# A change to a kernel

A Trainium2 kernel in raw Bass. Each change is traced through the code before it is run; then its result is given, and at the end why.

## The inputs

From the reference program:

~~~python
D_MODEL = 1024
BATCH = 1
SEQ = 256
DEPTH = 2
DEC_BATCH = 8
DEC_SEQ = 1
PAST_LEN = 256
PAGE_SIZE = 128
F32 = jnp.float32
EPS = 1e-6
POOL_WIDTH = D_MODEL // 4
POOL_GROUPS = 4
POOL_GROUP_WIDTH = POOL_WIDTH // POOL_GROUPS
POOL_WINDOWS = (2, 4, 8, 16)
POOL_PREV = max(POOL_WINDOWS) - 1
DIFF_HEADS = 4
DIFF_HEAD_DIM = D_MODEL // 16
DIFF_V_DIM = 2 * DIFF_HEAD_DIM
QK_WIDTH = DIFF_HEADS * 2 * DIFF_HEAD_DIM
ATTN_WIDTH = DIFF_HEADS * DIFF_V_DIM
Q_BLOCK = 128
SSM_WIDTH = D_MODEL // 4
SSM_GROUP_CH = 16
SSM_GROUPS = SSM_WIDTH // SSM_GROUP_CH
SSM_STATE = 64
DT_MIN = 0.001
DT_MAX = 0.1
IN_WIDTH = POOL_WIDTH + 2 * QK_WIDTH + ATTN_WIDTH + SSM_WIDTH
MIX_WIDTH = POOL_WIDTH + ATTN_WIDTH + SSM_WIDTH
NUM_BUCKETS = 32
MAX_EXACT = NUM_BUCKETS // 2
MAX_DISTANCE = 128
N_EXPERTS = 64
TOP_K = 8
N_EXPERT_GROUPS = 8
TOPK_GROUPS = 4
D_EXPERT = D_MODEL // 4
D_SHARED = D_EXPERT
ROUTED_SCALE = 2.5
kernel_name = 'hybrid_pool_diffattn_s5_moe_step'
~~~

The reference program's inputs, by name, type and shape:

~~~text
x_prompt: float32 [1, 256, 1024]
x_sample: float32 [8, 1, 1024]
cache_k: float32 [21, 2, 128, 4, 128]
cache_v: float32 [21, 2, 128, 4, 128]
state_pool: float32 [8, 2, 15, 256]
state_ssm_re: float32 [8, 2, 16, 64]
state_ssm_im: float32 [8, 2, 16, 64]
page_table: int32 [8, 2]
c_prompt: float32 [1, 1024]
c_sample: float32 [8, 1024]
rel_bias: float32 [32, 4]
w_ada: float32 [2, 1024, 6144]
b_ada: float32 [2, 6144]
norm1_g: float32 [2, 1024]
norm2_g: float32 [2, 1024]
final_g: float32 [1024]
w_in: float32 [2, 1024, 2048]
w_out: float32 [2, 1024, 1024]
pool_w: float32 [2, 4, 64, 64]
pool_scale: float32 [2, 256]
lam_q1: float32 [2, 64]
lam_k1: float32 [2, 64]
lam_q2: float32 [2, 64]
lam_k2: float32 [2, 64]
subln_g: float32 [2, 128]
ssm_a_re: float32 [2, 16, 64]
ssm_a_im: float32 [2, 16, 64]
ssm_log_dt: float32 [2, 16]
ssm_b_re: float32 [2, 16, 64, 16]
ssm_b_im: float32 [2, 16, 64, 16]
ssm_c_re: float32 [2, 16, 16, 64]
ssm_c_im: float32 [2, 16, 16, 64]
ssm_d: float32 [2, 256]
glu_w: float32 [2, 256, 256]
glu_b: float32 [2, 256]
router_w: float32 [2, 1024, 64]
router_bias: float32 [2, 64]
exp_w_gate: float32 [2, 64, 1024, 256]
exp_w_up: float32 [2, 64, 1024, 256]
exp_w_down: float32 [2, 64, 256, 1024]
shared_w_gate: float32 [2, 1024, 256]
shared_w_up: float32 [2, 1024, 256]
shared_w_down: float32 [2, 256, 1024]
~~~

## The kernel

This version passes the check below. Parts that the changes do not touch are left out, as marked.

~~~python
import math
import numpy as np
import concourse.bass as bass
from concourse import mybir
F32 = mybir.dt.float32
I32 = mybir.dt.int32
U32 = mybir.dt.uint32
ACT = mybir.ActivationFunctionType
ALU = mybir.AluOpType
AX = mybir.AxisListType
P = 128
D = 1024
# ... lines 13 to 19 left out
POOL_W, HEADS, HD, VD = 256, 4, 64, 128
# ... lines 21 to 36 left out
ADA_SEGS, IN_SEGS, OUT_SEGS = 6 * D // 256, IN_W // 256, D // 256
WIDE_ADA, WIDE_IN = ADA_SEGS // 2, IN_SEGS // 2
ADA_FIRST = 4
ADA_IN = {ADA_FIRST: 5, ADA_FIRST + 1: 8, ADA_FIRST + 2: 11}
ADA_ATTN = ADA_FIRST + len(ADA_IN)
ADA_RING = ADA_ATTN + 1
ADA_LOAD = {ADA_FIRST: 1, ADA_FIRST + 1: 2, ADA_FIRST + 2: 3, ADA_FIRST + 3: 4}
WIDE_OUT = WIDE_IN + WIDE_ADA - ADA_RING
WIDE_SHARED = WIDE_OUT + 1
WIDE_FILLS = WIDE_SHARED + 1
NARROW_OUT = 2 * (ADA_RING - ADA_FIRST)
# ... lines 48 to 152 left out
def program(nc, a, out):
# ... lines 154 to 226 left out
    ps = keep(nc.psum_tensor("ps", [P, 8, 512], F32))
# ... lines 228 to 337 left out
    ada_loaded = [sig(f"ada_loaded{q}", 32) for q in range(ADA_FIRST)]
    x_part = sig("x_part", KD)
    ada_made = sig("ada_made", 12)
    ada_copied = sig("ada_copied", 12)
    ada_turned = sig("ada_turned", 12)
    ada_late = sig("ada_late", WIDE_ADA - ADA_FIRST)
# ... lines 344 to 377 left out
    pool_mixed = sig("pool_mixed", 2)
# ... lines 379 to 384 left out
    pool_sample, st_ready, y_ready, ssm_mixed, dec_scored, dec_max, comb_ready, w32_ready, o_ready, o_var, o_root = \
# ... lines 386 to 450 left out
    def modrow_at(q):
        if q < ADA_FIRST:
            return modrow[:, q % 2, :]
        return rowsP[:, 2 + q % 2, :] if q in ADA_IN else modrow_late[:, q % 4, :]
    def wide_at(layer, f):
        return wide_loaded[f % 2], 32 * (layer * (WIDE_FILLS // 2) + f // 2 + 1)
# ... lines 457 to 508 left out
    def _(sp):
# ... lines 510 to 515 left out
        def wait_wide(layer, f):
            if f < 2:
                sp.wait_ge(ada_made.sem, ada_made.by(layer, (2, 4)[f]))
            elif f < WIDE_IN + 2:
# ... lines 520 to 522 left out
        def wide_fill(layer, f):
            ada, win = a["w_ada"][layer], a["w_in"][layer]
            wait_wide(layer, f)
            for j in range(2):
                w, s = (win, ORDER[4 * f + 2 * j] // 2) if f < WIDE_IN else (ada, 2 * (f - WIDE_IN + ADA_RING) + j)
# ... lines 528 to 531 left out
        def narrow_ada(layer, q):
            if q > ADA_FIRST:
                sp.wait_ge(ada_made.sem, ada_made.by(layer, q))
            elif layer == 0:
# ... lines 536 to 548 left out
        for q in range(ADA_FIRST):
            early_ada(0, q)
        for layer in range(DEPTH):
            wout = a["w_out"][layer]
            for f in range(WIDE_OUT):
# ... lines 554 to 557 left out
                for q in range(ADA_FIRST, ADA_RING):
                    if ADA_LOAD[q] == f:
                        narrow_ada(layer, q)
            wait_wide(layer, WIDE_OUT)
            for j in range(2):
                sp.dma_start(seg(wide[:, WIDE_OUT % 2, 0])[:, 4 * j:4 * j + 4],
                             columns(wout, 0)[:, 4 * j:4 * j + 4]).then_inc(wide_loaded[WIDE_OUT % 2], 16)
# ... lines 565 to 573 left out
            def gate_up(n):
# ... lines 575 to 577 left out
                elif n == 1:
                    sp.wait_ge(ada_late.sem, ada_late.by(layer, WIDE_ADA - ADA_FIRST))
                    sp.wait_ge(ssm_mixed.sem, ssm_mixed.by(layer, 1))
                elif n == 2:
                    sp.wait_ge(out_first_used.sem, out_first_used.by(layer, 1))
                elif n == 3:
                    sp.wait_ge(hrows_stored.sem, hrows_stored.by(layer, 48))
                elif n == 4:
# ... lines 586 to 591 left out
            def down(n):
# ... lines 593 to 595 left out
                elif n == 1:
                    sp.wait_ge(out_made.sem, out_made.by(layer, KD))
                elif n == 2:
                    sp.wait_ge(sh_down.sem, sh_down.by(layer, KD))
                elif n == 3:
# ... lines 601 to 621 left out
            if layer + 1 < DEPTH:
                for q in range(ADA_FIRST):
# ... lines 624 to 642 left out
    def _(pool):
# ... lines 644 to 667 left out
        for layer in range(DEPTH):
# ... lines 669 to 675 left out
            pool.wait_ge(ada_made.sem, ada_made.by(layer, ADA_FIRST))
# ... lines 677 to 788 left out
    def _(pe):
# ... lines 790 to 824 left out
        def ada(layer, q, bank):
            if q < ADA_FIRST:
                pe.wait_ge(ada_loaded[q].sem, ada_loaded[q].by(layer, 32))
                w = early_at(layer, q)
            elif q < ADA_RING:
                for j in range(2):
                    pe.wait_ge(*narrow_at(layer, 2 * (q - ADA_FIRST) + j))
                w = narrow
            else:
                f = q - ADA_RING + WIDE_IN
                pe.wait_ge(*wide_at(layer, f))
                w = wide[:, f % 2]
            seg = w.rearrange("p j (k n) -> p k j n", k=KD)
            for n in range(KD // 4):
                for g in range(4):
                    ins = mm(ps[32 * g:32 * g + 32, bank, :], condT[:, 2 * g + n, :], seg[:, 2 * g + n],
                             start=n == 0, stop=n == KD // 4 - 1, skip_group_check=True, tile_position=(0, 32 * g))
            ins.then_inc(ada_made.sem, 1)
        def ada_turn(layer, q, bank, first):
            pe.wait_ge(ada_copied.sem, ada_copied.by(layer, q + 1))
            rows_ = modrow_at(q)
            for j in range(4):
                ins = mm(ps[:, bank, first + NC * j:first + NC * j + NC], rows_[:, P * j:P * j + P], cst[:, K_SUM:K_SUM + NC],
                         start=True, stop=True)
            ins.then_inc(ada_turned.sem, 1)
        def ada_early(layer):
            for q in range(ADA_FIRST):
                if q >= 2:
                    pe.wait_ge(ada_copied.sem, ada_copied.by(layer, q - 1))
                ada(layer, q, q % 2)
                if q >= 1:
                    ada_turn(layer, q - 1, 2, 4 * NC * (q - 1))
                if (layer, q) == (0, 1):
                    turn_mid(0, 7)
            ada_turn(layer, ADA_FIRST - 1, 2, 4 * NC * (ADA_FIRST - 1))
# ... lines 860 to 876 left out
        for layer in range(DEPTH):
            def W(s, k=1):
                pe.wait_ge(s.sem, s.by(layer, k))
# ... lines 880 to 910 left out
            def mix_pool(c):
# ... lines 912 to 915 left out
                else:
                    W(pool_mixed, c)
# ... lines 918 to 926 left out
            for i, c in enumerate(ORDER):
                f = i // 4
                if i % 4 == 0:
                    pe.wait_ge(*wide_at(layer, f))
# ... lines 931 to 939 left out
                for q in ADA_IN:
                    if i == ADA_IN[q]:
                        if q > ADA_FIRST:
                            W(ada_late, q - ADA_FIRST)
                        ada(layer, q, 5)
                    elif i == ADA_IN[q] + 1:
                        ada_turn(layer, q, 5, 0)
                if i == 1:
                    W(crow_ready)
                    for r in range(2):
                        for t in range(2):
                            ins = turn(ps[:, 6, P * (2 * r + t):P * (2 * r + t) + P], crow2[:, r, t, :], P)
                    ins.then_inc(c_turned.sem, 1)
                    W(bpad_ready)
                    for r in range(2):
                        for t in range(2):
                            ins = turn(ps[:, 7, P * (2 * r + t):P * (2 * r + t) + P],
                                       bpad[:, r, 4 * t:4 * t + 4].rearrange("p k h c -> p (k h c)"), P)
                    ins.then_inc(b_turned.sem, 1)
                elif i == 2:
                    W(proj_copied, 2)
                    W(cb_copied, 2)
                    drive(0)
                elif i == 4:
                    drive(1)
                elif i == 5:
                    read_out(0)
                    if layer == 0:
                        turn_late(0)
                elif i == 8:
                    drive(2)
                elif i == 9:
                    mix_pool(0)
                elif i == 10:
                    read_out(1)
                    mix_pool(1)
                elif i == 12:
                    drive(3)
                    W(pool_mixed, 2)
                    W(proj_copied, 12)
                    turn_rows(C_K, 0, 7)
                elif i == 13:
                    W(ada_late, len(ADA_IN))
                    read_out(2)
                    W(rows_out, 1)
                    turn_rows(C_K, 1, 7)
            W(proj_copied, PROJ)
            turn_samples(C_Q, HEADS, 0)
            W(rows_out, 2)
            turn_rows(C_V, 0, 7)
            turn_rows(C_V, 1, 1)
            read_out(3)
            W(rows_out, 3)
            turn_samples(C_K, HEADS, 0)
            W(bu_used, SC // 2)
            W(rows_out, 4)
            turn_samples(C_V, HEADS, 7)
            W(rows_out, 5)
            turn_samples(C_POOL, 2, 1)
            W(rows_out, 6)
            for c in range(2):
                ins = turn(ps[0:PREV, 0, P * c:P * c + P], projT[:, c, NP_ - PREV:NP_], P)
            ins.then_inc(rows_made.sem, 1)
            W(st_ready)
            turn(ps[0:2 * SC, 6, 0:P], stF[:, :, :].rearrange("p a b -> p (a b)"), P)
            turn(ps[:, 6, P:2 * P], stS[:, :, :, :].rearrange("p a b c -> p (a b c)"), P).then_inc(st_turned.sem, 1)
            for b in range(NS):
                if b == 6:
                    W(st_copied)
                    warm(6, 2)
                if b >= 2:
                    W(dec_products, b - 1)
                mm(ps[:, 2 + b % 2, :], selb[:, b, :], rowsS[:, 0:512], start=True, stop=True)\
                    .then_inc(q_spread.sem, 1)
                if b == 1:
                    W(gelu_ready)
                    for c in range(2):
                        for k in range(2):
                            ins = mm(ps[:, 4 + c, 0:T], gluw[:, k, P * c:P * c + P], zv[:, k, :], start=k == 0, stop=k == 1)
                    ins.then_inc(glu_made.sem, 1)
                elif b == 2:
                    W(rows_out, 9)
                    ada(layer, ADA_ATTN, 0)
                elif b == 3:
                    ada(layer, ADA_ATTN + 1, 1)
                elif b == 4:
                    W(glu_gate)
# ... lines 1027 to 1033 stand in the diff
            mm(ps[0:ROWS, 6, PAST:PAST + 1], prodm[:, :, :, :].rearrange("p a b c -> p (a b c)"), ones[:, 0:1],
               start=True, stop=True).then_inc(dec_turned.sem, 1)
            def scores(n):
                h, i = n // 2, n % 2
                keys = P * (i + 1)
                if n >= 2:
                    W(biased_ready, n - 1)
                for m in range(2):
                    rows_ = slice(HD * m, HD * m + HD)
                    ins = mm(ps[:, 2 - 2 * i + m, 0:keys], projT[rows_, C_Q + h, P * i:P * i + P],
                             projT[rows_, C_K + h, 0:keys], start=True, stop=True, skip_group_check=True)
                ins.then_inc(scored.sem, 1)
            W(dec_products, NS)
            scores(0)
            W(ada_copied, ADA_ATTN + 2)
            scores(1)
            W(ada_late, len(ADA_IN) + 1)
# ... lines 1051 to 1062 stand in the diff
                for g in range(PAGES):
                    ins = mm(ps[32 * j:32 * j + 32, 5, :], w32[:, g, b, :], vpages[b][:, g, :], start=b < 4 and g == 0,
                             stop=j > 0 and b >= 4 and g == PAGES - 1, skip_group_check=True, tile_position=(0, 32 * j))
                if b == NS - 1:
# ... lines 1067 to 1076 stand in the diff
                w = (wide[:, WIDE_OUT % 2, 0] if s == 0 else narrow[:, (s - 1) % 2]).rearrange("p (k n) -> p k n", k=KD)
                for k in ks:
                    if c == 0 and k in out_order[4:]:
                        W(attn_mixed, k - 1)
                    ins = mm(ps[:, OUT_BANK[c % 4], 0:T], w[:, k, P * (c % 2):P * (c % 2) + P], mixT[:, k, :],
                             start=k == out_order[0], stop=k == out_order[-1])
                    if (c, k) == (2, out_order[4]):
                        ins.then_inc(out_first_used.sem, 1)
# ... lines 1085 to 1093 stand in the diff
                mm(ps[:, 4, P:NP_], rowsP[:, 3, P * h:P * h + P], sbuf_wT[:, h % 2, 1, P:NP_],
# ... lines 1095 to 1131 stand in the diff
                ins = mm(ps[32 * h:32 * h + 32, 4, 0:T], ones[:, 0:32], osq[:, h, :], start=True, stop=True,
                         skip_group_check=True, tile_position=(0, 32 * h))
            ins.then_inc(o_sums.sem, 1)
            W(biased_ready, 2 * HEADS)
            pe.wait_ge(*narrow_at(layer, NARROW_OUT))
            for c in range(2, 4):
                out_part(c, out_order[:4])
            W(o_root)
            for h in range(HEADS):
                mm(ps[:, SPREAD_BANK[h], 0:T], ones[32 * h:32 * h + 1, :], oroot[32 * h:32 * h + 1, :], start=True, stop=True,
                   skip_group_check=True, tile_position=(32 * h, 0)).then_inc(o_spread.sem, 1)
            for c in range(4):
                out_part(c, out_order[4:]).then_inc(out_made.sem, 1)
            for c in range(4, KD):
                if c % 2 == 0:
                    pe.wait_ge(*narrow_at(layer, NARROW_OUT + c // 2 - 1))
                W(out_added, c - 3)
                out_part(c, out_order).then_inc(out_made.sem, 1)
            sum_squares(4, squares_2, layer, sumsq.sem)
            warm(7, 6)
            for k in range(KD):
                W(h_ready, KD + 1 + k)
                ins = mm(ps[0:NE, 5, 0:T], rw[:, k, :], hT[:, k, :], start=k == 0, stop=k == KD - 1)
                if k == 0:
                    ins.then_inc(out_last_used.sem, 1)
            ins.then_inc(logits.sem, 1)
            for t in range(3):
                n = P if t < 2 else NS
                for g in range(2):
                    if 2 * t + g >= 2:
                        W(htok_copied, 2 * t + g - 1)
                    for k in range(4):
                        ins = turn(ps[0:n, (4, 7)[g], P * k:P * k + P], hT[:, 4 * g + k, P * t:P * t + n], P)
                    ins.then_inc(htok_made.sem, 1)
                if t == 0:
                    W(scores_sig)
                    for u in range(3):
                        m = P if u < 2 else NS
                        ins = times_one(ps[0:m, 6, NE * u:NE * u + NE], scT[:, P * u:P * u + m], NE)
                    ins.then_inc(scores_turned.sem, 1)
            pe.wait_ge(*wide_at(layer, WIDE_SHARED))
            for f in range(4):
                w = wide[:, 1, f // 2].rearrange("p (k n) -> p k n", k=KD)
                for k in range(KD):
                    ins = mm(ps[:, f, 0:T], w[:, k, P * (f % 2):P * (f % 2) + P], hT[:, k, :], start=k == 0, stop=k == KD - 1)
                if f in (1, 3):
                    ins.then_inc(sh_made.sem, 1)
                if f == 0:
                    W(chosen_ready)
                    before = cst[:, K_BEFORE:K_BEFORE + P]
                    for t in range(4):
                        dst = ps[:, 6, NE * t:NE * t + NE]
                        for u in range(min(t, 2) + 1):
                            ins = mm(dst, before if u == t else ones, chosen[:, u, :], start=u == 0, stop=u == t, skip_group_check=True)
                        if t == 3:
                            ins = mm(dst, ones[0:NS, :], chosen[0:NS, 2, :], start=False, stop=True, skip_group_check=True)
                    ins.then_inc(places_made.sem, 1)
            for t in range(3):
                n = P if t < 2 else NS
                W(picks_ready, t + 1)
                for k in range(TOPK):
                    ins = mm(ps[:, 6, 256:256 + BLOCKS], pick_a[t % 2][0:n, k, :], pick_b[0:n, t, k, :],
                             start=t + k == 0, stop=(t, k) == (2, TOPK - 1), skip_group_check=True)
                ins.then_inc(table_made.sem, 1)
            W(sh_act)
            pe.wait_ge(*narrow_at(layer, NARROW_SHARED))
            w = narrow[:, 1].rearrange("p (k n) -> p k n", k=2)
            W(htok_copied, 6)
            for c in range(KD):
                if c >= 3:
                    W(sh_copied, c - 2)
                for k in range(2):
                    ins = mm(ps[:, (4, 5, 7)[c % 3], 0:T], w[:, k, P * c:P * c + P], act_sh[:, k, :], start=k == 0, stop=k == 1)
                ins.then_inc(sh_down.sem, 1)
            def turn_x(n):
                pe.wait_ge(*gathered_at(layer, n))
                if n >= 2:
                    W(x_copied, n - 1)
                for k in range(4):
                    ins = turn(ps[:, n % 2, P * k:P * k + P], xg[n % NX][:, P * k:P * k + P], P)
# ... lines 1212 to 1283 left out
    def _(se):
# ... lines 1285 to 1298 left out
        def ada_copy(layer, q, bank):
            se.wait_ge(ada_made.sem, ada_made.by(layer, q + 1))
            if q >= ADA_ATTN:
                se.wait_ge(ada_turned.sem, ada_turned.by(layer, q - 3))
            elif q >= 2:
                se.wait_ge(ada_turned.sem, ada_turned.by(layer, q - 1))
            act_(modrow_at(q), ps[:, bank, :], ACT.Copy).then_inc(ada_copied.sem, 1)
# ... lines 1306 to 1326 left out
        def shift(layer, first, c0):
            for k in range(KD):
                se.wait_ge(h_scaled.sem, h_scaled.by(layer, first + k + 1))
                act_(hT[:, k, 0:NP_], hT[:, k, 0:NP_], ACT.Identity, bias=modT[:, c0 + k, 0:1]).then_inc(h_ready.sem, 1)
        def sines(layer, p):
            se.wait_ge(angle_ready.sem, angle_ready.by(layer, 2 + p))
            a0, a1 = ang[:, 2 * (p % 2)], ang[:, 2 * (p % 2) + 1]
            act_(sinT[:, 2 * p:2 * p + 2, :], a0, ACT.Sin)
            chain(act_(a1, a0, ACT.Abs))
            act_(cosT[:, 2 * p:2 * p + 2, :], a1, ACT.Sin, bias=quarter, scale=-1.0).then_inc(sines_ready.sem, 1)
        square(x_part, squares_1, 0)
        prepare_exp(0)
        prepare_more(0)
        prepare_sin(0)
        se.wait_ge(var_ready.sem, var_ready.by(0, 1))
        root()
        se.wait_ge(skew_moved, 16)
        se.wait_ge(start_vector, 2)
        for q in range(ADA_FIRST):
            ada_copy(0, q, q % 2)
        sines(0, 0)
        for layer in range(DEPTH):
            def W(s, k=1):
                se.wait_ge(s.sem, s.by(layer, k))
            def ada_columns(q, bank, first):
                W(ada_turned, q + 1)
                act_(modT[:, 4 * q:4 * q + 4, :], ps[:, bank, first:first + 4 * NC].rearrange("p (a b) -> p a b", b=NC),
                     ACT.Copy).then_inc(ada_late.sem, 1)
            if layer > 0:
                W(var_ready, 1)
                root()
            shift(layer, 0, 0)
            rows_to = [(rowsP[:, 0, :], ps[:, 7, :]), (rowsP[:, 1, :], ps[:, 7, :]), (rowsS[:, 0:512], ps[0:NS, 0, :]),
                       (rowsP[:, 2, :], ps[:, 7, :]), (rowsP[:, 3, :], ps[:, 1, :]), (rowsS[:, 512:1024], ps[0:NS, 0, :]),
                       (rowsS[:, 1024:1536], ps[0:NS, 7, :]), (rowsS[:, 1536:1792], ps[0:NS, 1, 0:256]),
                       (poolrow[:, :], ps[0:PREV, 0, 0:256])]
            def copy_rows(n):
                W(rows_made, n + 1)
                act_(rows_to[n][0], rows_to[n][1], ACT.Copy).then_inc(rows_out.sem, 1)
            for i, c in enumerate(ORDER):
                W(proj_made, i + 1)
                act_(projT[:, c, :], ps[:, i % 2, 0:T], ACT.Copy).then_inc(proj_copied.sem, 1)
                for q in ADA_IN:
                    if i == ADA_IN[q]:
                        ada_copy(layer, q, 5)
                    elif i == ADA_IN[q] + 1:
                        ada_columns(q, 5, 0)
                if layer > 0 and i == 0:
                    sines(layer, 0)
                if i == 2:
                    sines(layer, 1)
                if i == 1:
                    W(b_turned)
                    act_(bbT[:, :, :, :].rearrange("p a b c -> p (a b c)"), ps[:, 7, :], ACT.Copy).then_inc(cb_copied.sem, 1)
                elif i == 7:
                    sines(layer, 2)
                    if layer == 0:
                        prepare_lam(0)
                elif i in (9, 10):
                    n = i - 9
                    W(pool_made, n + 1)
                    act_(mixT[:, n, :], ps[:, 7, 0:T], ACT.Copy, scale=pT[:, R_PS + n:R_PS + n + 1]).then_inc(pool_mixed.sem, 1)
                elif i == 12:
                    sines(layer, 3)
                    se.wait_ge(cache_stored, layer + 1)
                    copy_rows(0)
                elif i == 13:
                    copy_rows(1)
            for n in range(2, 9):
                copy_rows(n)
            W(st_turned)
            act_(strow[0:2 * SC, 0, :], ps[0:2 * SC, 6, 0:P], ACT.Copy)
            act_(strow[:, 1, :], ps[:, 6, P:2 * P], ACT.Copy).then_inc(st_copied.sem, 1)
            W(y_ready)
            act_(zv, yv, ACT.Gelu_apprx_tanh).then_inc(gelu_ready.sem, 1)
            W(glu_made)
            for c in range(2):
                ins = act_(gv[:, c, :], ps[:, 4 + c, 0:T], ACT.Sigmoid, bias=pT[:, R_GB + c:R_GB + c + 1])
            ins.then_inc(glu_gate.sem, 1)
            ada_copy(layer, ADA_ATTN, 0)
# ... lines 1407 to 1413 stand in the diff
            ada_columns(ADA_ATTN + 1, 4, 256)
            ada_columns(ADA_ATTN + 2, 5, 0)
            def exps(n):
                keys = P * (n % 2 + 1)
                W(negmax, n + 1)
                for m in range(2):
                    ins = act_(sbuf_p[:, n % 2, m, 0:keys], sbuf_s[:, n % 2, m, 0:keys], ACT.Exp,
                               bias=sm[:, 12 + 2 * (n % 2) + m:13 + 2 * (n % 2) + m],
                               accum_out=sm[:, 16 + 2 * (n % 2) + m:17 + 2 * (n % 2) + m])
                ins.then_inc(probs.sem, 1)
            def turned(n):
                h, i = n // 2, n % 2
                W(w_turned, n + 1)
                if h >= 2:
                    W(pv_made, h - 1)
                act_(sbuf_wT[:, h % 2, 0:i + 1, P * i:P * i + P],
                     ps[:, 6, 0:P * (i + 1)].rearrange("p (t q) -> p t q", t=i + 1), ACT.Copy)\
# ... lines 1431 to 1438 stand in the diff
            def square_values(h):
                W(pv_copied, h + 1)
                if h == 0:
                    W(dec_pv, 4)
                act_(osq[:, h, 0:NP_], oT[:, h, 0:NP_], ACT.Square)
            for n in range(2 * HEADS):
# ... lines 1445 to 1458 stand in the diff
            square_values(HEADS - 1)
            W(o_ready)
            act_(osq[:, :, NP_:T], oT[:, :, NP_:T], ACT.Square).then_inc(o_squared.sem, 1)
            W(o_var)
            act_(oroot, oroot, ACT.Sqrt).then_inc(o_sd.sem, 1)
            W(pool_prompt)
            for k in range(KD):
                W(out_added, k + 1)
                act_(hT[:, k, :], xT[:, k, :], ACT.Square).then_inc(squares_2.sem, 1)
            W(ssm_mixed)
            W(var_ready, 2)
            root()
            shift(layer, KD, 24)
            def copy_x(n):
                W(x_turned, n + 1)
                if n == 0:
                    W(table_made, 3)
                elif n >= 2:
                    W(gu_made, n - 1)
                act_(xTs[n % 2][:, :, :].rearrange("p k r -> p (k r)"), ps[:, n % 2, :], ACT.Copy).then_inc(x_copied.sem, 1)
            W(logits)
            act_(scT, ps[0:NE, 5, 0:T], ACT.Sigmoid).then_inc(scores_sig.sem, 1)
            for t in range(3):
                n = P if t < 2 else NS
                for g in range(2):
                    W(htok_made, 2 * t + g + 1)
                    act_(htok[0:n, t, :].rearrange("p (k q) -> p q k", k=KD)[:, 64 * g:64 * g + 64, :],
                         ps[0:n, (4, 7)[g], :].rearrange("p (q k) -> p q k", k=KD), ACT.Copy).then_inc(htok_copied.sem, 1)
            W(sh_made, 1)
            act_(act_sh[:, :, :], ps[:, 0:2, 0:T], ACT.Silu).then_inc(sh_silu.sem, 1)
            se.wait_ge(cache_stored, layer + 2)
            for c in range(KD):
                W(sh_down, c + 1)
                bank = (4, 5, 7)[c % 3]
                act_(shared_p[:, c, :], ps[:, bank, 0:NP_], ACT.Copy, scale=modT[:, 40 + c, 0:1])
                act_(shared_s[:, c, :], ps[:, bank, NP_:T], ACT.Copy).then_inc(sh_copied.sem, 1)
            copy_x(0)
            W(spare_ready)
            for n in range(NSTEP):
                W(gu_made, n + 1)
                act_(silu[:, n % 2, :], ps[:, 2 + n % 2, 0:128], ACT.Silu).then_inc(silu_ready.sem, 1)
                if n == 0:
                    copy_x(1)
                if n + 2 < NSTEP:
                    copy_x(n + 2)
                if layer + 1 < DEPTH and n == PREP_STEP + 2:
                    prepare_exp(layer + 1)
                elif layer + 1 < DEPTH and n == PREP_STEP + 4:
                    prepare_more(layer + 1)
                    prepare_sin(layer + 1)
                elif layer + 1 < DEPTH and n == PREP_STEP + 9:
                    prepare_lam(layer + 1)
            if layer + 1 < DEPTH:
                for q in range(ADA_FIRST):
                    ada_copy(layer + 1, q, q % 2)
            square(x_part, squares_1, layer + 1)
        se.wait_ge(var_ready.sem, var_ready.by(DEPTH, 1))
        act_(rstd[:, :], rstd[:, :], ACT.Sqrt).then_inc(sd_ready.sem, 1)
        yrows = projT[:, :, :].rearrange("p a b -> p (a b)")[:, 0:3 * D].rearrange("p (a b) -> p a b", a=3)
        for t in range(3):
            n = P if t < 2 else NS
            se.wait_ge(last["turned"], t + 1)
            for g in range(2):
                act_(yrows[0:n, t, 512 * g:512 * g + 512], ps[0:n, 1 + 2 * t + g, :], ACT.Copy).then_inc(last["copied"], 1)
    @block.vector
    def _(dve):
        v = nc.vector
        ts, tt, stt, cp = v.tensor_scalar, v.tensor_tensor, v.scalar_tensor_tensor, v.tensor_copy
        chain = Links(dve, vlink)
        v.memset(sm[:, 0:1], math.pi / 2)
        dve.wait_ge(start_loaded, 16 * 8)
        cp(relbw[:, :, :], relb[:, :].unsqueeze(2).to_broadcast([32, HEADS, P]))
        for m in range(2):
            ins = cp(relbs[:, :, :, m], relb[:, :].unsqueeze(1).to_broadcast([32, NS, HEADS]))
        ins.then_inc(start_vector, 1)
        for k in range(KD):
            dve.wait_ge(start_ready, k + 1)
            cp(xT[:, k, :], ps[:, k % 4, 0:T]).then_inc(x_part.sem, 1)
        dve.wait_ge(start_ready, KD + HEADS + 1)
        dve.wait_ge(start_copied_a, HEADS)
# ... lines 1539 to 1560 left out
        S = lambda n: sp_[:, n, :]
# ... lines 1562 to 1639 left out
        def modulate(layer):
            dve.wait_ge(ada_turned.sem, ada_turned.by(layer, ADA_FIRST))
# ... lines 1642 to 1671 left out
        for layer in range(DEPTH):
            def W(s, k=1):
                dve.wait_ge(s.sem, s.by(layer, k))
# ... lines 1675 to 1788 left out
            for b in range(NS):
# ... lines 1790 to 1800 left out
                if b == 3:
                    W(glu_gate)
                    tt(mixT[:, 6:8, :], zv, gv, ALU.mult).then_inc(ssm_mixed.sem, 1)
# ... lines 1804 to 1820 left out
            ins.then_inc(w32_ready.sem, 1)
            for n in range(2 * HEADS):
# ... lines 1823 to 1825 left out
                if n == 6:
# ... lines 1827 to 1829 left out
                    ins.then_inc(o_ready.sem, 1)
            W(ada_late, 2 + HEADS)
# ... lines 1832 to 1839 left out
            W(o_ready)
# ... lines 1841 to 1865 left out
            W(ada_late, WIDE_ADA - ADA_FIRST)
# ... lines 1867 to 1971 left out
            for n in range(NSTEP):
# ... lines 1973 to 1985 left out
                elif layer + 1 < DEPTH and n == PREP_STEP + 3:
                    prepare_angle(layer + 1)
                elif layer + 1 < DEPTH and n == PREP_STEP + 5:
                    prepare_mid(layer + 1)
                elif layer + 1 < DEPTH and n == PREP_STEP + 7:
                    prepare_bc(layer + 1)
                elif layer + 1 < DEPTH and n == PREP_STEP + 8:
                    prepare_late(layer + 1)
                elif layer + 1 < DEPTH and n == PREP_STEP + 10:
# ... lines 1995 to 2051 left out
~~~

## The check

Each version is built for the chip and then run in the instruction-level simulator with its race detector on. The run must end, and the outputs must be finite and agree with the reference within bounds. A version can fail by a data race, a semaphore race, a deadlock, NaN or inf, wrong values, a read of memory that it has not written, or a refusal by the build. The simulator fills memory that was never written with NaN and refuses most reads of bytes that still belong to an earlier tile.

## Change 1, to the kernel above

~~~diff
--- before.py
+++ after.py
@@ -1027,7 +1027,6 @@
                     ada_turn(layer, ADA_ATTN, 4, 256)
                 elif b == 5:
                     ada(layer, ADA_ATTN + 2, 5)
-            ada(layer, ADA_ATTN + 3, 7)
             pe.wait_ge(dec_scored.sem, dec_scored.by(layer, 1))
             for g in range(PAGES):
                 times_one(ps[0:ROWS, 6, P * g:P * g + P], decS[:, g, :], P)
@@ -1051,12 +1050,10 @@
             ada_turn(layer, ADA_ATTN + 1, 4, 256)
             ada_turn(layer, ADA_ATTN + 2, 5, 0)
             W(comb_ready)
-            W(ada_copied, ADA_ATTN + 4)
             for g in range(PAGES):
                 mm(ps[:, 7, 32 * g:32 * g + 32], pe64[:, P * g:P * g + P], comb[:, :], start=True, stop=True)
             mm(ps[0:NS, 7, 64:96], aps[:, :], comb[:, :], start=True, stop=True).then_inc(dec_weights.sem, 1)
-            W(w32_ready)
-            W(ada_late, len(ADA_IN) + 3)
+            scores(2)
             def decode_values(b):
                 j = b % 4
                 pe.wait_ge(v_loaded[j].sem, v_loaded[j].by(layer, 32 * (b // 4 + 1)))
@@ -1067,10 +1064,6 @@
                     ins = mm(ps[0:32, 5, :], wself[:, :], rowsS[:, 1024:1536], start=False, stop=True, skip_group_check=True,
                              tile_position=(0, 0))
                 ins.then_inc(dec_pv.sem, 1)
-            for b in range(4):
-                decode_values(b)
-            ada(layer, WIDE_ADA - 1, 4)
-            ada_turn(layer, WIDE_ADA - 2, 7, 0)
             out_order = [0, 1, 6, 7, 2, 3, 4, 5]
             def out_part(c, ks):
                 s = c // 2
@@ -1085,9 +1078,7 @@
                 return ins
             def prompt_values(h):
                 W(w_copied, 2 * h + 2)
-                if h == 0:
-                    W(ada_copied, WIDE_ADA)
-                else:
+                if h >= 1:
                     W(pv_copied, h)
                 mm(ps[:, 4, 0:NP_], rowsP[:, 2, P * h:P * h + P], sbuf_wT[:, h % 2, 0, :],
                    start=True, stop=False)
@@ -1095,37 +1086,49 @@
                    start=False, stop=True).then_inc(pv_made.sem, 1)
             for n in range(2 * HEADS):
                 h, i = n // 2, n % 2
-                if n + 2 < 2 * HEADS:
+                if n >= 1 and n + 2 < 2 * HEADS:
                     scores(n + 2)
                 if i == 0 and h >= 1:
                     prompt_values(h - 1)
-                if n == 2:
-                    W(ada_late, WIDE_ADA - ADA_FIRST - 1)
-                    ada_turn(layer, WIDE_ADA - 1, 7, 256)
-                elif n == 2 * HEADS - 2:
-                    W(pool_mixed, 2)
-                    W(ssm_mixed)
-                    W(ada_late, WIDE_ADA - ADA_FIRST)
-                    pe.wait_ge(*wide_at(layer, WIDE_OUT))
-                    out_part(1, out_order[:4])
-                elif n == 2 * HEADS - 1:
-                    W(o_ready)
-                    out_part(0, out_order[:4])
                 if n >= 1:
                     W(w_copied, n)
                 W(w_ready, n + 1)
                 for t in range(i + 1):
                     ins = turn(ps[:, 6, P * t:P * t + P], sbuf_w[:, n % 2, P * t:P * t + P], P)
                 ins.then_inc(w_turned.sem, 1)
-                if n == 1:
+                if n == 0:
+                    W(w32_ready)
+                    W(ada_late, len(ADA_IN) + 3)
+                    for b in range(4):
+                        decode_values(b)
+                elif n == 1:
+                    ada(layer, WIDE_ADA - 2, 7)
+                elif n == 2:
+                    W(ada_copied, WIDE_ADA - 1)
+                    ada(layer, WIDE_ADA - 1, 7)
+                elif n == 3:
                     for b in range(4, NS):
                         decode_values(b)
+                elif n == 4:
+                    W(ada_copied, WIDE_ADA)
+                    ada_turn(layer, WIDE_ADA - 2, 7, 0)
+                    ada_turn(layer, WIDE_ADA - 1, 7, 64)
+                elif n == 6:
+                    W(pool_mixed, 2)
+                    W(ssm_mixed)
+                    W(ada_late, WIDE_ADA - ADA_FIRST)
+                    pe.wait_ge(*wide_at(layer, WIDE_OUT))
+                    out_part(1, out_order[:2])
+                elif n == 7:
+                    out_part(1, out_order[2:4])
                 elif n == 5:
                     pe.wait_ge(dec_o_copied.sem, dec_o_copied.by(layer, 1))
                     for k in range(HEADS):
                         ins = mm(ps[:, 5, 32 * k:32 * k + 32], od[:, P * k:P * k + P], cst[:, K_SUM:K_SUM + 32], start=True, stop=True)
                     ins.then_inc(dec_o_turned.sem, 1)
             prompt_values(HEADS - 1)
+            W(o_ready)
+            out_part(0, out_order[:4])
             W(pv_copied, HEADS)
             W(o_squared)
             for h in range(HEADS):
@@ -1407,7 +1410,6 @@
             ada_copy(layer, ADA_ATTN + 1, 1)
             ada_columns(ADA_ATTN, 4, 256)
             ada_copy(layer, ADA_ATTN + 2, 5)
-            ada_copy(layer, ADA_ATTN + 3, 7)
             W(dec_max)
             act_(pe64[:, :], pe64[:, :], ACT.Exp, bias=sm[0:ROWS, 9:10], accum_out=sm[0:ROWS, 10:11])\
                 .then_inc(dec_exp.sem, 1)
@@ -1431,8 +1433,6 @@
                     .then_inc(w_copied.sem, 1)
             exps(0)
             exps(1)
-            ada_copy(layer, WIDE_ADA - 1, 4)
-            ada_columns(WIDE_ADA - 2, 7, 0)
             def copy_values(h):
                 W(pv_made, h + 1)
                 act_(oT[:, h, 0:NP_], ps[:, 4, 0:NP_], ACT.Copy).then_inc(pv_copied.sem, 1)
@@ -1445,14 +1445,18 @@
                 h = n // 2
                 if n % 2 == 0 and h >= 1:
                     copy_values(h - 1)
-                if n == 2:
-                    ada_columns(WIDE_ADA - 1, 7, 256)
                 turned(n)
                 if n + 2 < 2 * HEADS:
                     exps(n + 2)
                 if n % 2 == 0 and h >= 1:
                     square_values(h - 1)
-                if n == 3:
+                if n == 1:
+                    ada_copy(layer, WIDE_ADA - 2, 7)
+                elif n == 2:
+                    ada_copy(layer, WIDE_ADA - 1, 7)
+                elif n == 4:
+                    ada_columns(WIDE_ADA - 2, 7, 0)
+                    ada_columns(WIDE_ADA - 1, 7, 64)
                     W(dec_pv, NS)
                     act_(od, ps[:, 5, :], ACT.Copy).then_inc(dec_o_copied.sem, 1)
             copy_values(HEADS - 1)
~~~

### Trace

1. The diff, in order.
- PE: `ada(layer, ADA_ATTN + 3, 7)` leaves the point before the decode scores (bank 7, `ada_made`).
- PE: `W(ada_copied, ADA_ATTN + 4)` before the bank 7 decode weights goes. `scores(2)` replaces `W(w32_ready)` and the `ada_late` wait.
- PE: the block with `decode_values(0..3)`, `ada(layer, WIDE_ADA - 1, 4)` and `ada_turn(layer, WIDE_ADA - 2, 7, 0)` goes.
- PE: `prompt_values(0)` loses `W(ada_copied, WIDE_ADA)` (bank 4).
- PE loop: late ada work, decode values and out parts are placed after the turn of each n. Both late turns go to bank 7 at columns 0 and 64. `W(o_ready)` with `out_part(0, ...)` moves past the loop.
- ACT: copies of q 10 and 11 move to n == 1 and n == 2 and read bank 7. Columns of both, and the `od` copy, move to n == 4.

2. Constants. `IN_W` is 2048, so `IN_SEGS` = 8, `WIDE_IN` = 4, `WIDE_ADA` = 12. `ADA_ATTN` = 7, `ADA_RING` = 8, `WIDE_OUT` = 8. Hence q = 10 uses fill f = 6 and wide slot 0, and q = 11 uses f = 7 and slot 1. `modrow_late[:, q % 4]` gives 7→3, 8→0, 9→1, 10→2, 11→3. `ada_late` counts q 4 to 11 as 1 to 8.

3. Does the decode weight write to bank 7 lose a guard? The removed wait protected the ada(10) data, which is no longer there. The earlier users of bank 7 are row copies, covered by `W(rows_out, 9)` at b == 2. Closed.

4. Can `scores(2)` deadlock before `w32_ready`? It waits `biased_ready` 1, which needs `scored` 1, issued earlier. If DVE handles w32 first, it needs `dec_weights`, also issued before. The `ada_turned` 9 and 10 that ACT needs before `exps(0)` are issued earlier as well. Banks 2 and 3 are released by `biased_ready` 1. In the loop, n = 0 skips scores, n = 1 issues scores(3), n = 5 issues scores(7): each is issued once.

5. Bank 5 at n = 0: `W(ada_late, len(ADA_IN) + 3)` is 6, so the columns of q = 9 have been read before decode values start there. b = 4..7 accumulate at n = 3, with no other bank 5 write between. ACT reads at its n = 4 after `W(dec_pv, NS)`, and PE n = 5 waits `dec_o_copied`. Closed.

6. Bank 4 for `prompt_values(0)` at n = 2: its last use is the turn of q = 8 at column 256, read before `ada_late` 5. The wait for 6 at n = 0 covers it, and ada(11) no longer uses bank 4. Closed.

7. Bank 7 for ada(10) at n = 1: the decode weights were consumed before `w32_ready`, awaited at n = 0 (that DVE consumer is left out, its final increment is printed). ACT n = 1 copies after `ada_made` 11. PE n = 2 waits `ada_copied` 11, then writes ada(11) into bank 7. ACT n = 2 copies it after `ada_made` 12. PE n = 4 waits `ada_copied` 12. Row slot 3 is reused for q = 11 after `ada_turned` 8, so q = 7 has been turned. Data flow closes.

8. Deadlock around n = 1..5. ACT n = 1 needs `w_turned` 2 and `negmax` 4 (scores(3), PE n = 1). ACT n = 2 needs `pv_made` 1, `w_turned` 3, `negmax` 5 and `dec_pv` 4, all issued by PE n = 2 before its wait or without it. PE's wait for `ada_copied` 11 depends only on ACT n = 1. ACT n = 4 needs `w_turned` 5, `negmax` 7 (scores(6), PE n = 4) and `ada_turned` 11 and 12, issued by PE n = 4. PE n = 5 then needs `dec_o_copied`. No cycle.

9. Late turns at n = 4 on PE:
`ada_turn(layer, WIDE_ADA - 2, 7, 0)` then `ada_turn(layer, WIDE_ADA - 1, 7, 64)`.
The first ends with `ada_turned` reaching 11. The second begins with `pe.wait_ge(ada_copied.sem, ...q + 1)`, that is 12, already met. It then writes bank 7 from column 64 and raises 12.
Do the columns overlap? The definition of `NC` is left out. With one prompt condition plus eight samples it would be 9, so 36 columns, below 64. The bytes are then disjoint.

10. The reader: ACT n == 4, `ada_columns(WIDE_ADA - 2, 7, 0)` does `W(ada_turned, q + 1)` with q = 10, thus 11, and reads bank 7 on all partitions. Does anything order this read with the PE write of q = 11 in the same bank? Before it ACT has waited for `w_turned` 5, `negmax` 7, `pv_made` 2 and `ada_turned` 11. Each comes from PE work issued before the second turn. In the other direction, the PE wait before the second turn is `ada_copied` 12, raised at ACT n = 2, before the read. So neither precedes the other. The old code had `W(ada_late, WIDE_ADA - ADA_FIRST - 1)`, that is `ada_late` 7, before the second turn, and that wait goes with the removed block.

11. Do disjoint columns excuse it? The Trainium skill's page on PSUM says that two engines in the same bank and quadrant collide even at different addresses, TensorE write against ScalarE read included, and asks for semaphore guards by bank. Both accesses cover all four quadrants. ACT usually has `exps(6)` and a square to do first, which makes actual overlap unlikely in time, but no semaphore enforces that.

12. Remaining places. `out_part(1, ...)` in two pieces starts at k = `out_order[0]` and continues without start. It waits `pool_mixed`, `ssm_mixed`, `ada_late` 8 and wide fill 8, whose slot 0 is freed by ada(10) at n = 1 (the exact fill wait is left out). `out_part(0, ...)` still follows `W(o_ready)`, which needs only PE n = 5. `OUT_BANK` is left out.

13. Weighing: queues progress and values flow correctly. The fault that stands is the unordered bank 7 pair, the PE write for q = 11 against the ACT read for q = 10. The forecast is a data race reported as a PSUM bank conflict. The remaining doubt is whether the detector judges by bank or by bytes.

Verdict before the run: it fails with a data race (chance of passing: 27 in 100).

### Result

The version failed with a data race.

~~~text
PsumBankConflict: PSUM bank conflict (core 0): Activation READ(ps) and the earlier PE WRITE(ps) both use PSUM bank 7, partitions 0-31, and nothing orders them: the earlier instruction is PE instruction #480 and engine Activation is only synchronized with PE instructions through #476.
Prior Instruction I-4347 :  PE Matmult out=[dt.float32@ps_set+3675:[[4096, 128], [1, 9]]] in=[dt.float32@cst_set+1676:[[1708, 128], [1, 9]], dt.float32@modrow_late_49_set+1920:[[2048, 128], [1, 128]]] start_tensor_calc=True stop_tensor_calc=True tile_size=(128, 128) tile_position=(0, 0)  update:S[ada_turned]++1
Current Instruction I-12206 : ACT Activation wait:S[ada_turned]>=11 out=[dt.float32@modT_set+360:[[432, 128], [1, 36]]] in=[dt.float32@ps_set+3584:[[4096, 128], [1, 36]], 0, 1, 0] func=ActivationFunctionType.Copy  update:S[ada_late]++1
~~~

## Trying a fix

Step 10 found this fault. PE instruction #480 is the q = 11 turn at column 64; the Activation read at column 0 waits for `ada_turned` 11, which covers PE only through #476. The second turn needs the dropped `ada_late` 7 wait directly before it.

~~~diff
--- before.py
+++ after.py
@@ -1113,4 +1113,5 @@
                     W(ada_copied, WIDE_ADA)
                     ada_turn(layer, WIDE_ADA - 2, 7, 0)
+                    W(ada_late, WIDE_ADA - ADA_FIRST - 1)
                     ada_turn(layer, WIDE_ADA - 1, 7, 64)
                 elif n == 6:
~~~

`ada_late` 7 is raised by the q = 10 column read itself, so the second turn follows it. The wait closes no cycle: `scores(6)`, `prompt_values(1)`, the turn of n = 4 and the first late turn are all issued before it, and ACT needs nothing later from PE to reach that read. The remaining risk is a hidden fault in the left-out fill waits, `OUT_BANK` or the DVE loop; passing is likelier than not. Chance of passing: 80 in 100.

The patched version passed the check.

The run confirms that the added wait for `ada_late` 7 clears the bank 7 conflict and leads to no deadlock; it was not run on a chip. Instruction #480 is the fourth and last matmul of the q = 11 turn, at columns 91 to 99; the turn as a whole begins at column 64. The patch cures the fault and keeps the change's order. PE now stands at n == 4 until ACT has read the columns of q = 10. The second turn, with its wait, could instead open n == 5, ahead of the wait on `dec_o_copied`; no run tested that.

## Why change 1 failed

The deciding rule is bank rather than address: a TensorE write and a ScalarE read of one bank and quadrant need an order between them even at disjoint columns. It stands in the Trainium skill's PSUM page, which measured such a pair raising `PSUM_COLLISION`, so a chip would be harmed whenever the two overlap in time; this kernel on a chip is not run. Before the change, `W(ada_late, WIDE_ADA - ADA_FIRST - 1)` protected these lines.

The trace in hindsight. The forecast was right. Steps 10 and 11 decided it, and both hold: the first found the missing order, the second supplied the bank rule.

Step 9 supposed nine columns per matmul without the definition of `NC`; the message's access patterns confirm it. The result also settles step 13's doubt: the checker judges by bank. The patched version bears out that the dropped wait was the missing guard.

Step 11's "unlikely in time" is a guess that no run shows. Step 12's claim that `o_ready` needs only PE n = 5 rests on left-out vector lines, and its fill wait (on the sync queue) and the contents of `OUT_BANK` are left out too; step 7 leans on a left-out consumer. The patched version passed with these places untouched.

To carry over. When two TensorE results are packed into one PSUM bank and a wait between them is dropped, check that the read of the first and the write of the second are still ordered one way or the other wherever they share a quadrant, even if the columns are disjoint.
